# A change to a kernel

A Trainium2 kernel in Tile. Each change is traced through the code before it is run; then its result is given, and at the end why.

## The inputs

From the reference program:

~~~python
D_MODEL = 1024
BATCH = 1
SEQ = 256
DEPTH = 2
DEC_BATCH = 1
DEC_SEQ = 256
PAST_LEN = 128
MLA_HEADS = 8
MLA_Q_LORA = 384
MLA_KV_LORA = 256
MLA_NOPE = 64
MLA_ROPE = 32
MLA_V = 64
MLA_QK = MLA_NOPE + MLA_ROPE
ROPE_THETA = 10000.0
Q_BLOCK = 128
RG_WIDTH = 512
RG_BLOCKS = 8
RG_BW = RG_WIDTH // RG_BLOCKS
RG_CONV = 4
RG_C = 8.0
GDN_HEADS = 4
GDN_DK = 128
GDN_DV = 128
GDN_CONV = 4
GDN_CHUNK = 64
N_BRANCH = 3
BRANCH_WIDTH = 512
D_FF = 2816
FFN_CONV = 3
EPS = 1e-6
IN_SPLITS = (MLA_Q_LORA, MLA_KV_LORA + MLA_ROPE, RG_WIDTH, RG_WIDTH,
             GDN_HEADS * (2 * GDN_DK + GDN_DV), GDN_HEADS * GDN_DV,
             2 * GDN_HEADS, 2 * GDN_HEADS, N_BRANCH * D_MODEL)
N_IN = sum(IN_SPLITS)
kernel_name = 'hybrid_mla_rglru_gdn_encoder'
~~~

The reference program's inputs, by name, type and shape:

~~~text
x_prompt: float32 [1, 256, 1024]
x_sample: float32 [1, 256, 1024]
c_prompt: float32 [1, 1024]
c_sample: float32 [1, 1024]
ln1_g: float32 [2, 1024]
w_mod: float32 [2, 1024, 6144]
b_mod: float32 [2, 6144]
w_in: float32 [2, 1024, 6832]
mla_q_norm_g: float32 [2, 384]
mla_w_uq: float32 [2, 384, 768]
mla_kv_norm_g: float32 [2, 256]
mla_w_ukv: float32 [2, 256, 1024]
rg_conv_w: float32 [2, 4, 512]
rg_conv_b: float32 [2, 512]
rg_w_a: float32 [2, 2, 8, 64, 64]
rg_b_a: float32 [2, 2, 512]
rg_w_i: float32 [2, 2, 8, 64, 64]
rg_b_i: float32 [2, 2, 512]
rg_lam: float32 [2, 2, 512]
gdn_conv_w: float32 [2, 4, 1536]
gdn_a_log: float32 [2, 2, 4]
gdn_dt_bias: float32 [2, 2, 4]
gdn_norm_g: float32 [2, 128]
w_branch: float32 [2, 3, 512, 1024]
w_out: float32 [2, 1024, 1024]
ln2_g: float32 [2, 1024]
ffn_w_up: float32 [2, 1024, 5632]
ffn_conv_w: float32 [2, 3, 5632]
ffn_conv_b: float32 [2, 5632]
ffn_w_down: float32 [2, 2816, 1024]
final_norm_g: float32 [1024]
~~~

## The kernel

This version passes the check below. Parts that the changes do not touch are left out, as marked.

~~~python
from contextlib import ExitStack
import numpy as np
import concourse.bass as bass
import concourse.tile as tile
from concourse import mybir
F32 = mybir.dt.float32
F32R = mybir.dt.float32r
BF16 = mybir.dt.bfloat16
AF = mybir.ActivationFunctionType
ALU = mybir.AluOpType
AX = mybir.AxisListType
PSUM = bass.MemoryType.PSUM
DRAM = bass.MemoryType.DRAM
P = 128
T = 512
S = 256
DM = 1024
DEPTH = 2
NFF = 22
# ... lines 20 to 26 stand in the diff
    o += [("uq", j) for j in range(6)] + [("uk", j) for j in range(4)] + [("pad",), ("uv",)]
    o += [("gate", 0, d) for d in range(8)] + [("br", 0, d) for d in range(8)]
    o += [("close",)]
    o += gdn(1)
    o += [("x", 0), ("x", 1), ("g", 0), ("b", 0), ("x", 2), ("g", 1), ("b", 1), ("x", 3), ("g", 2)]
    o += gdn(2)
    o += [("b", 2), ("g", 3), ("b", 3)]
    for d in range(8):
        o += [("gate", 1, d), ("br", 1, d)]
        if d == 3:
            o += gdn(3)
    o += [("z", h) for h in range(4)]
    o += [("gate", 2, d) for d in range(8)] + [("br", 2, d) for d in range(8)]
    o += [("close2",), ("out3",)] + [("out", d) for d in range(3, 8)]
# ... lines 41 to 47 stand in the diff
NU = sum(SIZE[j[0]] for j in JOBS)
NCH = -(-NU // UC)
PV = {}
_n = 0
for _name, _w in [("ln1_g", 8), ("ln2_g", 8), ("b_mod", 48), ("q_norm_g", 3), ("kv_norm_g", 2),
                  ("rg_conv_w", 16), ("rg_conv_b", 4), ("rg_b_a", 8), ("rg_b_i", 8), ("rg_lam", 8),
                  ("gdn_conv_w", 48), ("gdn_norm_g", 1), ("ffn_conv_w", 132), ("ffn_conv_b", 44),
                  ("a_log", 8), ("dt_bias", 8)]:
    PV[_name] = (_n, _w)
    _n += _w
NPV = _n
CC = {}
_n = 0
for _name, _w in [("ident", 128), ("ones", 128), ("incf", 128), ("incb", 128), ("strf", 128),
# ... lines 62 to 65 left out
def constants():
    c = np.zeros((P, NCC), np.float32)
    def put(name, a):
        o, w = CC[name]
        c[:, o:o + w] = a
    m = np.arange(P)[:, None]
    i = np.arange(P)[None, :]
    put("ident", m == i)
    put("ones", 1.0)
    put("incf", m <= i)
    put("incb", m >= i)
    put("strf", m > i)
    put("strb", m < i)
# ... lines 79 to 85 left out
    put("sel", sel)
    inv = (1.0 / (np.float32(10000.0) ** (np.arange(0, 32, 2, dtype=np.float32) / np.float32(32)))).astype(np.float32)
    ang = (np.arange(S, dtype=np.float32)[None, :] * inv[:, None]).astype(np.float32)
    cos, sin = np.cos(ang), np.sin(ang)
    scale = np.float32(96.0 ** -0.5)
    rope = np.zeros((P, 3, S), np.float32)
    rope[:, 0] = np.tile(cos, (8, 1)) * scale
# ... lines 93 to 105 left out
class Event:
    def __init__(self, drv):
        self.drv, self.t = drv, None
    def set(self, delay=0.0):
        self.t = self.drv.now + delay
class Driver:
    def __init__(self):
        self.now = 0.0
        self.tasks = []
        self.spare = []
    def event(self):
        return Event(self)
    def spawn(self, gen):
        self.tasks.append([self.now, gen])
        self.poll()
# ... lines 121 to 133 left out
    def until(self, ev):
        while not self._ready(ev):
            before = self.now, len(self.tasks)
            ran = False
            for task in list(self.tasks):
                if task in self.tasks and self._ready(task[0]):
                    self._step(task, self.tasks)
                    ran = True
            if ran:
                continue
            if self.spare:
                task = self.spare[0]
                self._step(task, self.spare)
                continue
            wakes = [w[0].t if isinstance(w[0], Event) else w[0] for w in self.tasks] + [ev.t]
            wakes = [w for w in wakes if w is not None and w > self.now]
            assert wakes, "nothing to wait for"
            self.now = min(wakes)
    def drain_spare(self):
        while self.spare:
            self._step(self.spare[0], self.spare)
    def finish(self):
        while self.tasks:
            ev = self.event()
# ... lines 158 to 161 left out
class Tensor:
    def __init__(self, pe, drv):
        self.pe, self.drv = pe, drv
    def matmul(self, out, lhsT, rhs, **kw):
        n = rhs.free_size()
        if lhsT.dtype == F32:
            m = lhsT.free_size()
            t = max(4 * 0.42 * n, 1.06 * m) * (m / 128.0 if m < 128 else 1.0)
        else:
            t = max(0.42 * n, 107.0)
        self.drv.now += t * 1e-3
        return self.pe.matmul(out, lhsT, rhs, **kw)
    def transpose(self, out, in_, ident):
        self.drv.now += 0.11
        return self.pe.transpose(out, in_, ident)
def body(tc, xT, cT, wall, wmod, pvec, fng, cst, neg, rope, xinit, yT, dbg=None):
# ... lines 178 to 182 left out
def _body(es, tc, nc, xT, cT, wall, wmod, pvec, fng, cst, neg, rope, xinit, yT, dbg):
    V, A, G = nc.vector, nc.scalar, nc.gpsimd
    drv = Driver()
    PE = Tensor(nc.tensor, drv)
    depth = pvec.shape[1]
    cp = es.enter_context(tc.tile_pool(name="const", bufs=1))
    xp = es.enter_context(tc.tile_pool(name="xm", bufs=8))
    hp = es.enter_context(tc.tile_pool(name="h", bufs=1))
    wp = es.enter_context(tc.tile_pool(name="w", bufs=2))
    sp = es.enter_context(tc.tile_pool(name="small", bufs=1))
    mm = es.enter_context(tc.tile_pool(name="mm", bufs=3, space=PSUM))
    aux = es.enter_context(tc.tile_pool(name="aux", bufs=5, space=PSUM))
# ... lines 195 to 200 left out
    pv = cp.tile([P, depth, NPV], F32, name="pv")
    nc.scalar.dma_start(pv, pvec)
    fg = cp.tile([P, 8], F32, name="fg")
    nc.scalar.dma_start(fg, fng)
    csil = cp.tile([P, 8, 32], F32, name="csil")
    ident, ones = C("ident"), C("ones")
# ... lines 207 to 215 left out
    epsc = {EPS: column(EPS, "eps1"), 4 * EPS: column(4 * EPS, "eps4")}
    tiny = column(1e-30, "tiny")
    dx = [dp.tile([8, P, 32], F32, name=f"dx{i}", tag=f"dx{i}", bufs=1) for i in range(2)]
    def debug(name, ap):
        if dbg is None or name not in dbg:
            return
        o = nc.dram_tensor("dbg_" + name, tuple(ap.shape), F32, kind="ExternalOutput").ap()
        nc.sync.dma_start(o, ap)
    def mul(out, a, b, eng=None):
        (eng or V).tensor_tensor(out, a, b, ALU.mult)
    def add(out, a, b, eng=None):
        (eng or V).tensor_tensor(out, a, b, ALU.add)
    def sub(out, a, b, eng=None):
        (eng or V).tensor_tensor(out, a, b, ALU.subtract)
    def stt(out, a, s, b, op0, op1):
        V.scalar_tensor_tensor(out, a, s, b, op0, op1)
    def f32(ap):
        return ap.bitcast(F32)
    def split(x, hi, lo, pool=False):
        if pool:
            G.tensor_scalar(hi, x, 1.0, 0.0, ALU.mult, ALU.add)
        else:
            A.copy(hi, x)
        sub(lo, x, f32(hi))
    def aux_tile(shape=(P, T), name="aux"):
        return aux.tile(list(shape), F32, name=name, tag="aux")
    def bc(ap, n):
# ... lines 243 to 267 stand in the diff
            sub(wl, raw, f32(wh))
            state["piece"] = (wh, wl)
        wh, wl = state["piece"]
        o = (u % UC) * P
        state["u"] = u + 1
        return wh[:, o:o + P], wl[:, o:o + P]
    def bank():
        return mm.tile([P, T], F32, name="mm_" + state["job"], tag="mm")
    def mm3(ps, w, x, first, last):
        PE.matmul(ps, w[0], x[0], start=first, stop=False)
        PE.matmul(ps, w[0], x[1], start=False, stop=False)
        PE.matmul(ps, w[1], x[0], start=False, stop=last)
    def gemm(xs):
        ps = bank()
        for k, x in enumerate(xs):
# ... lines 283 to 336 stand in the diff
    def softplus(out, x, n):
        e = sp.tile([P, 32], F32, name="spe", tag="spe")[:, 0:n]
        z = sp.tile([P, 32], F32, name="spz", tag="spz")[:, 0:n]
        q = sp.tile([P, 32], F32, name="spq", tag="spq")[:, 0:n]
        V.tensor_scalar(e, x, -1.0, None, ALU.mult)
        V.tensor_tensor(e, e, x, ALU.min)
        A.activation(e, e, AF.Exp)
        V.tensor_scalar(z, e, 2.0, None, ALU.add)
        V.reciprocal(z, z)
        mul(z, z, e)
        mul(e, z, z)
        V.tensor_scalar(q, e, 1.0 / 19, 1.0 / 17, ALU.mult, ALU.add)
        for d in (15, 13, 11, 9, 7, 5, 3, 1):
            mul(q, q, e)
            V.tensor_scalar(q, q, 1.0 / d, None, ALU.add)
        stt(q, q, 2.0, z, ALU.mult, ALU.mult)
        stt(out, x, 0.0, q, ALU.max, ALU.add)
    def setup(l):
        def pcol(name):
            o, w = PV[name]
            return pv[:, l, o:o + w]
        d = {}
        t = sp.tile([P, 8], F32, name="p_sp", tag="p_sp", bufs=2)
        nl = sp.tile([P, 8], F32, name="p_nl", tag="p_nl", bufs=2)
# ... lines 361 to 364 left out
        t = sp.tile([P, 16], F32, name="p_hb", tag="p_hb", bufs=2)
        o, _ = PV["rg_b_a"]
        V.tensor_scalar(t, pv[:, l, o:o + 16], 0.5, None, ALU.mult)
        d["hb"] = t
        t = sp.tile([P, 1], F32, name="p_ng", tag="p_ng", bufs=2)
        V.tensor_scalar(t, pcol("gdn_norm_g"), 0.5, None, ALU.mult)
        d["ng"] = t
        t = sp.tile([P, 8], F32, name="p_ea", tag="p_ea", bufs=2)
        A.activation(t, pcol("a_log"), AF.Exp)
# ... lines 374 to 376 left out
    def conv(dst, ps, w, bias, lo):
        if bias is None:
            A.activation(dst, ps, AF.Copy, scale=w[lo])
        else:
            A.activation(dst, ps, AF.Identity, bias=bias, scale=w[lo])
        d3, p3 = halves(dst), halves(ps)
        for k in range(len(w)):
            s = k - lo
            if s < 0:
# ... lines 386 to 401 stand in the diff
            out.append((hh, hl))
            debug(f"h{which}_{k}_{l}", t)
        return out
    def square_sum(x, acc, k, pool, tag, bufs):
        if k == 0:
            A.activation(acc, x, AF.Square)
        else:
# ... lines 409 to 414 stand in the diff
        drv.until(ev)
    def run(gen):
        for _ in gen:
            pass
    xs = []
    with tc.tile_pool(name="start", bufs=1) as stp:
        negs = stp.tile([P, 2, P], F32, name="negs")
        nc.scalar.dma_start(negs, neg)
        for d in range(2):
            V.tensor_copy(negm[d], negs[:, d, :])
        zero = stp.tile([P, 8, 32], F32, name="zero")
        G.memset(zero, 0.0)
# ... lines 427 to 452 stand in the diff
        state["l"], state["u"] = l, 0
        pr = prm[l]
        def pcol(name, i=None):
            o, w = PV[name]
            return pv[:, l, o:o + w] if i is None else pv[:, l, o + i:o + i + 1]
        stack = ExitStack()
# ... lines 459 to 465 stand in the diff
        ev_cq, ev_ckv, ev_q, ev_mla = (drv.event() for _ in range(4))
        lr = {"raws": [], "acc": None}
        Kt = mp.tile([96, 8, T], F32, name="Kt", tag="Kt")
        Qt = mp.tile([96, 8, T], F32, name="Qt", tag="Qt")
        Vt = mp.tile([P, 4, T], F32, name="Vt", tag="Vt")
        rt_ = mp.tile([P, 3, S], F32, name="rope", tag="rope")
        nc.scalar.dma_start(rt_, rope)
        def rep2(ap):
            return ap.unsqueeze(1).to_broadcast([ap.shape[0], 2, S])
        def key_rope(misc):
            rk = rt_[:, 2, :]
            kr1 = mp.tile([32, T], F32, name="kr1", tag="m2", bufs=M2)
            kr2 = mp.tile([32, T], F32, name="kr2", tag="m2", bufs=M2)
            mul(halves(kr1), halves(misc[0:32]), rep2(rk[0:32]))
            mul(halves(kr2), halves(misc[32:64]), rep2(rk[32:64]))
            add(Kt[64:96, 0, :], kr1, kr2)
            for hd in range(1, 8):
                G.tensor_scalar(Kt[64:96, hd, :], Kt[64:96, 0, :], 1.0, 0.0, ALU.mult, ALU.add)
        def low_rank_in(ps, i, n, gname, out, ev):
            if i == 0:
                lr["raws"] = []
                lr["acc"] = mp.tile([P, T], F32, name="lracc", tag="m2", bufs=M2)
            t = mp.tile([P, T], F32, name="lr", tag="m2", bufs=M2)
            A.copy(t, ps)
            square_sum(t, lr["acc"], i, mp, "m2", M2)
            lr["raws"].append(t)
            if i == n - 1:
                drv.spawn(low_rank(lr["raws"], lr["acc"], n, gname, out, ev))
        def low_rank(raws, acc, n, gname, out, ev):
            yield 3.0
            r = rstd(acc, n * P, EPS)
            for i in range(n):
                stt(raws[i], raws[i], pcol(gname, i), r, ALU.mult, ALU.mult)
# ... lines 499 to 501 left out
                out.append((ch, cl))
            ev.set(8.0 + 1.8 * n)
        def query(j):
            if j == 0:
                drv.until(ev_cq)
            ps = gemm(cq)
            if j < 4:
                A.activation(Qt[0:64, 2 * j, :], ps[0:64], AF.Copy, scale=96.0 ** -0.5)
                A.activation(Qt[0:64, 2 * j + 1, :], ps[64:128], AF.Copy, scale=96.0 ** -0.5)
                return
            cosq, sinq = rep2(rt_[:, 0, :]), rep2(rt_[:, 1, :])
            a = mp.tile([P, T], F32, name="ra", tag="m2", bufs=M2)
            b = mp.tile([P, T], F32, name="rb", tag="m2", bufs=M2)
            mul(halves(a), halves(ps), cosq)
            mul(halves(b), halves(ps), sinq)
            lr["rope", j] = (a, b)
            if j == 5:
                (a, at), (b, bt) = lr["rope", 4], lr["rope", 5]
# ... lines 520 to 527 stand in the diff
            for k in range(2):
                first = unit()
                assert (state["u"] - 1) % 4 == 0
                o = ((state["u"] - 1) % UC) * P
                ws.append((state["piece"][0][:, o:o + T], state["piece"][1][:, o:o + T]))
                for _ in range(3):
                    unit()
            for t in range(4):
                ps = bank()
                sl = slice(t * P, (t + 1) * P)
                for k in range(2):
                    wh, wl = ws[k]
                    ch, cl = ckv[k]
                    PE.matmul(ps, ch[:, sl], wh, start=(k == 0), stop=False)
                    PE.matmul(ps, ch[:, sl], wl, start=False, stop=False)
                    PE.matmul(ps, cl[:, sl], wh, start=False, stop=(k == 1))
                    drv.poll()
                A.copy(Vt[:, t, :], ps)
        def attend(pairs):
            yield ev_q
            for j in pairs:
# ... lines 549 to 551 left out
                for g in range(2):
                    po = aux_tile((P, S), "att_o")
                    for e in range(2):
                        hd = 2 * j + e
                        ps = aux_tile((P, 2, S), "att_s")
                        for qb in range(2):
                            PE.matmul(ps[:, qb, :], Qt[:, hd, g * S + qb * P:g * S + (qb + 1) * P],
                                      Kt[:, hd, g * S:(g + 1) * S], start=True, stop=True)
                        st = mp.tile([P, 8], F32, name="st", tag="st", bufs=4)
                        V.tensor_reduce(st[:, 0:2], ps, AX.X, ALU.max, negate=True)
                        pt = mp.tile([P, 2, S], F32, name="pt", tag="m2", bufs=M2)
                        for qb in range(2):
                            A.activation(pt[:, qb, :], ps[:, qb, :], AF.Exp, bias=st[:, qb:qb + 1],
# ... lines 565 to 568 left out
                        yield 4.5
                        px = aux_tile((P, 2, S), "att_t")
# ... lines 571 to 576 left out
                        for kb in range(2):
                            PE.matmul(po[64 * e:64 * e + 64, :], Vt[:, 2 * g + kb, hd * 64:hd * 64 + 64],
                                      pT[:, kb, :], start=(kb == 0), stop=(kb == 1),
                                      tile_position=(0, 64 * e))
# ... lines 581 to 586 left out
        def rg_in(i):
            o, _ = PV["rg_conv_w"]
# ... lines 589 to 598 left out
        def rg_gate(i):
# ... lines 600 to 602 left out
            sq = ap.tile([P, T], F32, name="gsq", tag="rt", bufs=RT)
# ... lines 604 to 609 left out
        def rg_scan(i):
# ... lines 611 to 613 left out
            for d in range(2):
# ... lines 615 to 625 left out
                A.activation(a, s, AF.Exp, scale=-1.0)
                A.activation(s, s, AF.Tanh)
                A.activation(m, a, AF.Square)
                stt(m, m, 1.0, s, ALU.add, ALU.mult)
                f = 0 if d == 0 else S - 1
                V.memset(m[:, f::S], 1.0)
                V.memset(a[:, f::S], 0.0)
                A.activation(m, m, AF.Sqrt, bias=tiny, scale=0.0625)
                mul(u, u, m)
                if d == 0:
                    V.tensor_tensor_scan(s, a, u, 0.0, ALU.mult, ALU.add)
                else:
                    V.tensor_tensor_scan(s[:, ::-1], a[:, ::-1], u[:, ::-1], 0.0, ALU.mult, ALU.add)
                hs.append(s)
            add(hs[0], hs[0], hs[1])
            mul(xc, hs[0], gls[i])
            debug(f"org{i}_{l}", xc)
            split(xc, xh, xl, pool=True)
            o_rg.append((xh, xl))
            rev["all"] = drv.event()
            rev["all"].set(20.0)
        tg = {}
        def gate(b, d):
            ps = gemm(h)
# ... lines 650 to 654 left out
            A.activation(t, ps, AF.Tanh, scale=0.5)
            tg[b, d] = t
        def branch(b, d):
            if d == 0:
                drv.until((ev_mla, rev.get("all"), gdn.ev_o)[b])
            ps = gemm((o_mla, o_rg, gdn.o)[b])
            t = tg[b, d]
            stt(t, t, 1.0, ps, ALU.add, ALU.mult)
            if b:
                add(mixed[d], mixed[d], t)
            debug(f"mix{b}_{d}_{l}", mixed[d])
        def out_row(ps, d):
            xr = op_.tile([P, T], F32, name="xr", tag="xr", bufs=2)
            nc.scalar.dma_start(xr, xdram[:, d, :])
            t = xp.tile([P, T], F32, name="x", tag="x")
# ... lines 670 to 676 stand in the diff
        def up(ps, n):
            ow, _ = PV["ffn_conv_w"]
            j, e = n // 2, n % 2
            i = e * NFF + j
            t = fp.tile([P, T], F32, name="cv", tag="t", bufs=FT)
            conv(t, ps, [pv[:, l, ow + 44 * k + i:ow + 44 * k + i + 1] for k in range(3)],
                 pcol("ffn_conv_b", i), 1)
            uv.append(t)
            if e == 0:
                return
            sg = fp.tile([P, T], F32, name="sg", tag="t", bufs=FT)
            A.activation(sg, uv[1], AF.Tanh, scale=0.5)
            stt(sg, sg, 1.0, uv[1], ALU.add, ALU.mult)
            mul(sg, sg, uv[0])
            ah = fp.tile([P, T], F32R, name="ah", tag="ah", bufs=NFF)
            al = fp.tile([P, T], F32R, name="al", tag="al", bufs=NFF)
            split(sg, ah, al)
            acts.append((ah, al))
            uv.clear()
        last = l + 1 == depth
# ... lines 697 to 714 stand in the diff
                drv.spawn(gdn.part(k[1], ix[0], gemm(h)))
            elif k == "uq":
                query(ix[0])
            elif k == "uk":
                j = ix[0]
                if j == 0:
                    drv.until(ev_ckv)
                ps = gemm(ckv)
                A.copy(Kt[0:64, 2 * j, :], ps[0:64])
                V.tensor_copy(Kt[0:64, 2 * j + 1, :], ps[64:128])
            elif k == "pad":
                unit(), unit()
            elif k == "uv":
# ... lines 728 to 730 left out
                drv.spawn(attend((0, 1)))
                drv.spawn(attend((2, 3)))
            elif k == "gate":
                gate(*ix)
            elif k == "br":
                branch(*ix)
            elif k == "close":
                for t in range(8):
                    debug(f"K{t}_{l}", Kt[:, t, :])
                    debug(f"Q{t}_{l}", Qt[:, t, :])
                mstack.close()
                RT = 9
                ap = stack.enter_context(tc.tile_pool(name="rg", bufs=1))
                gdn.g2 = stack.enter_context(tc.tile_pool(name="g2", bufs=1))
                for hd in range(4):
                    drv.spawn(gdn.solve(hd))
            elif k == "x":
                rg_in(*ix)
            elif k == "g":
                rg_gate(*ix)
            elif k == "b":
                rg_scan(*ix)
            elif k == "z":
                hd = ix[0]
                ps = gemm(h)
                zt = ap.tile([P, T], F32, name="zt", tag="rt", bufs=RT)
                A.activation(zt, ps, AF.Tanh, scale=0.5)
                stt(zt, zt, 1.0, ps, ALU.add, ALU.mult)
                oh = ap.tile([P, T], F32R, name="goh", tag="xch", bufs=4)
                ol = ap.tile([P, T], F32R, name="gol", tag="xcl", bufs=4)
                gdn.gated(hd, zt, oh, ol)
            elif k == "close2":
                stack.close()
                ostack = ExitStack()
                op_ = ostack.enter_context(tc.tile_pool(name="outp", bufs=1))
                ms_ = []
                for d in range(8):
                    mh = op_.tile([P, T], F32R, name="mh", tag="mh", bufs=8)
                    ml = op_.tile([P, T], F32R, name="ml", tag="ml", bufs=8)
# ... lines 770 to 824 stand in the diff
                nc.sync.dma_start(yT[:, d, :], y)
        fstack.close()
class GDN:
    def __init__(self, nc, tc, env):
        self.__dict__.update(env)
        self.nc, self.tc = nc, tc
        self.heads = {}
        self.o = []
        self.ev_g, self.ev_o = self.drv.event(), self.drv.event()
        self.ev_k = [self.drv.event() for _ in range(4)]
        self.ev_on = [self.drv.event() for _ in range(4)]
        self.ev_free = [self.drv.event() for _ in range(4)]
        self.ev_a = [self.drv.event() for _ in range(4)]
        self.cw = [[self.pv[:, self.l, PV["gdn_conv_w"][0] + 12 * k + i:PV["gdn_conv_w"][0] + 12 * k + i + 1]
                    for k in range(4)] for i in range(12)]
    def gates(self, ab):
        V, A, G, PE = self.V, self.A, self.G, self.PE
        g1, C = self.g1, self.C
        yield 1.5
        ps = self.aux_tile((P, 4, 80), "gates")
# ... lines 845 to 851 left out
        V.tensor_tensor(al, ps[:, :, 64:72], dtb, ALU.add)
        A.activation(self.beta, ps[:, :, 72:80], AF.Tanh, scale=0.5)
        V.tensor_scalar(self.beta, self.beta, 0.5, 0.5, ALU.mult, ALU.add)
# ... lines 855 to 857 left out
        yield 9.0
        pc = self.aux_tile((P, 4, 16), "gates")
        for k, (m, d) in enumerate((("incf", 0), ("incb", 1), ("strf", 0), ("strb", 1))):
# ... lines 861 to 866 left out
        A.activation(ex, pc, AF.Exp)
# ... lines 868 to 878 left out
    def part(self, what, h, ps):
        V, A, G, PE = self.V, self.A, self.G, self.PE
# ... lines 881 to 885 left out
        hd = self.heads[h]
# ... lines 887 to 889 left out
        A.activation(s, c, AF.Tanh, scale=0.5)
# ... lines 891 to 901 left out
        slot = "kq".index(what)
# ... lines 903 to 919 left out
    def solve(self, h):
# ... lines 921 to 925 left out
        nc, V, A, G, PE = self.nc, self.V, self.A, self.G, self.PE
        g2, C = self.g2, self.C
        hd = self.heads[h]
# ... lines 929 to 962 left out
        at = E
        for u in range(2):
            pg = self.aux_tile((P, 2, 2, P), "gdn_gram")
            for v in range(2):
                sl = slice((2 * u + v) * P, (2 * u + v + 1) * P)
# ... lines 968 to 1016 left out
        for d in range(2):
            for t in range(4):
                for q in qs:
                    PE.matmul(pw[q, d, t, :], B[d][q, t, q], W[q, 0, d, t, :], start=True, stop=True,
                              tile_position=(q.start, q.start))
# ... lines 1022 to 1026 left out
        for d in range(2):
            for t in range(4):
                for q in qs:
                    PE.matmul(pw[q, 0, d, t, :], W[q, 1, d, t, :], vs[q, d, t, :], start=True, stop=True,
                              tile_position=(q.start, q.start))
                    PE.matmul(pw[q, 1, d, t, :], vs[q, d, t, :], W[q, 1, d, t, :], start=True, stop=True,
                              tile_position=(q.start, q.start))
# ... lines 1034 to 1037 left out
        for t in range(4):
            for p in range(2):
                a, b = qs[2 * p], qs[2 * p + 1]
                PE.matmul(pv_[b, t, :], B[0][a, t, b], W[a, 0, 0, t, :], start=True, stop=True,
                          tile_position=(a.start, b.start))
                PE.matmul(pv_[a, t, :], B[1][b, t, a], W[b, 0, 1, t, :], start=True, stop=True,
                          tile_position=(b.start, a.start))
# ... lines 1045 to 1053 left out
        py = self.aux_tile((P, 4, 32), "gdn_l32")
        for t in range(4):
            for p in range(2):
                a, b = qs[2 * p], qs[2 * p + 1]
                c = a if p else b
                PE.matmul(px[c, t, :], W[c, 1, p, t, :], vs[c, t, :], start=True, stop=True,
                          tile_position=(c.start, c.start))
                PE.matmul(py[a, t, :], vs[b, t, :], W[b, 1, 0, t, :], start=True, stop=True,
                          tile_position=(b.start, a.start))
                PE.matmul(py[b, t, :], vs[a, t, :], W[a, 1, 1, t, :], start=True, stop=True,
                          tile_position=(a.start, b.start))
# ... lines 1065 to 1079 left out
        py = self.aux_tile((P, 4, 64), "gdn_l64")
# ... lines 1081 to 1118 left out
        PE.matmul(po, self.zb, self.zb.unsqueeze(1).to_broadcast([P, 4, P]), start=True, stop=False,
                  skip_group_check=True)
# ... lines 1121 to 1128 left out
        on = g2.tile([P, T], F32, name="on", tag="on", bufs=4)
        pof = po.rearrange("p t n -> p (t n)")
        sq = g2.tile([P, T], F32, name="osq", tag="r", bufs=2)
# ... lines 1132 to 1138 left out
    def gated(self, h, zt, oh, ol):
        def task():
# ... lines 1141 to 1143 left out
            self.debug(f"ogdn{h}_{self.l}", on)
            self.split(on, oh, ol)
            self.o.append((oh, ol))
            if len(self.o) == 4:
                self.ev_o.set(9.0)
        self.drv.spawn(task())
# ... lines 1150 to 1152 left out
def pack(inp):
    f = {k: np.asarray(v) for k, v in inp.items()}
    depth = f["w_in"].shape[0]
    x = np.concatenate([f["x_prompt"][0], f["x_sample"][0]], 0)
    xT = x.T.reshape(8, P, T).transpose(1, 0, 2)
    c = np.concatenate([f["c_prompt"], f["c_sample"]], 0)
    cT = np.zeros((P, 8, 32), np.float32)
    cT[:, :, 0:2] = c.T.reshape(8, P, 2).transpose(1, 0, 2)
    wall = np.zeros((depth, NCH * UC, P, P), np.float32)
    pvec = np.zeros((P, depth, NPV), np.float32)
    wmod = np.zeros((depth, 12, 4, P, 2, T), np.float32)
    for l in range(depth):
        wi = f["w_in"][l]
        misc = np.zeros((DM, P), np.float32)
        misc[:, 0:32] = wi[:, 640:672]
        misc[:, 32:48] = wi[:, 656:672]
        misc[:, 48:64] = wi[:, 640:656]
        misc[:, 64:80] = wi[:, 3744:3760]
        seg = {"mla": _units(np.concatenate([misc, wi[:, 0:640]], 1)), "gdn": _units(wi[:, 1696:3232]),
               "x": _units(wi[:, 672:1184]), "g": _units(wi[:, 1184:1696]), "z": _units(wi[:, 3232:3744]),
               "gate": _units(wi[:, 3760:]), "out": _units(f["w_out"][l]), "down": _units(f["ffn_w_down"][l])}
        uq = f["mla_w_uq"][l].reshape(384, 8, 96)
        seg["uq"] = _units(np.concatenate([uq[:, :, 0:64].reshape(384, 512), uq[:, :, 64:80].reshape(384, P),
                                           uq[:, :, 80:96].reshape(384, P)], 1))
        ukv = f["mla_w_ukv"][l].reshape(256, 8, 128)
        seg["uk"] = _units(ukv[:, :, 0:64].reshape(256, 512))
        uv = ukv[:, :, 64:128].reshape(2, P, 4, P).transpose(0, 2, 1, 3).reshape(8, P, P)
        br = [_units(f["w_branch"][l, b]) for b in range(3)]
        up = _units(f["ffn_w_up"][l]).reshape(2, NFF, 8, P, P).transpose(1, 0, 2, 3, 4).reshape(2 * NFF, 8, P, P)
        blk = np.zeros((4, 2, 2, P, P), np.float32)
        for e, nm in enumerate(("rg_w_a", "rg_w_i")):
            w = f[nm][l].reshape(2, 4, 2, 64, 64)
            for s in range(2):
                blk[:, :, e, 64 * s:64 * s + 64, 64 * s:64 * s + 64] = w[:, :, s].transpose(1, 0, 2, 3)
        def side(w):
# ... lines 1188 to 1199 stand in the diff
                w = seg["gate"][8 * ix[0] + ix[1]]
            elif k == "br":
                w = br[ix[0]][ix[1]]
            elif k == "b":
                w = blk[ix[0]]
            elif k == "uv":
                w = uv
            elif k == "out3":
                w = side(seg["out"])
            elif k == "up3":
                w = side(up)
            elif k == "up":
                w = up[ix[0]]
            elif SIZE[k] and k != "pad":
                w = seg[k][ix[0]]
            n = SIZE[k]
            if n and k != "pad":
                wall[l, u:u + n] = w.reshape(n, P, P)
            u += n
        wmod[l] = f["w_mod"][l].reshape(4, 2, P, 12, T).transpose(3, 0, 2, 1, 4)
        def put(name, a):
            o, w = PV[name]
            pvec[:, l, o:o + w] = a
        ch = lambda v: np.asarray(v).reshape(-1, P).T
        put("ln1_g", ch(f["ln1_g"][l]))
        put("ln2_g", ch(f["ln2_g"][l]))
        put("b_mod", ch(f["b_mod"][l]))
        put("q_norm_g", ch(f["mla_q_norm_g"][l]))
        put("kv_norm_g", ch(f["mla_kv_norm_g"][l]))
        for nm in ("rg_conv_w", "rg_conv_b", "rg_b_a", "rg_b_i", "rg_lam", "gdn_conv_w", "gdn_norm_g",
                   "ffn_conv_w", "ffn_conv_b"):
            put(nm, ch(f[nm][l]))
        put("a_log", np.broadcast_to(f["gdn_a_log"][l].reshape(1, 8), (P, 8)))
        put("dt_bias", np.broadcast_to(f["gdn_dt_bias"][l].reshape(1, 8), (P, 8)))
    wall = wall.reshape(depth, NCH, UC, P, P).transpose(0, 1, 3, 2, 4).reshape(depth, NCH, P, UC * P)
    wmod = wmod.reshape(depth, 12, 4, P, 2 * T)
    fng = f["final_norm_g"].reshape(8, P).T
    return dict(xT=xT, cT=cT, wall=wall, wmod=wmod, pvec=pvec, fng=fng, **constants())
def kernel(**inputs):
# ... lines 1239 to 1242 left out
    for name, a in pack(inputs).items():
        a = np.ascontiguousarray(a)
        arrays[f"in_{name}_dram"] = a
        args.append(nc.dram_tensor(f"in_{name}_dram", a.shape, mybir.dt.from_np(a.dtype), kind="ExternalInput").ap())
    args.append(nc.dram_tensor("out_0_dram", (P, 8, T), F32, kind="ExternalOutput").ap())
# ... lines 1248 to 1252 left out
~~~

## The check

Each version is built for the chip and then run in the instruction-level simulator with its race detector on. The run must end, and the outputs must be finite and agree with the reference within bounds. A version can fail by a data race, a semaphore race, a deadlock, NaN or inf, wrong values, a read of memory that it has not written, or a refusal by the build. The simulator fills memory that was never written with NaN and refuses most reads of bytes that still belong to an earlier tile. Tile gives a tile its slot at its first write; tiles of one tag take their slots in the order in which the code first writes them, while other ready work may be reordered; a deadlock over slots is found when the kernel is built. The race detector takes semaphore waits and drains, with what follows from them, as order. Queue order serves between TensorE's matmuls and transposes, except in the row-tile case below; on another engine it does not order a compute instruction's write after an earlier compute instruction's read, whatever the distance. It also counts as data races, when nothing orders them, two engines on one PSUM bank and 32-partition quadrant, reads included; two matmuls from different row tiles of one tiling mode into one bank and quadrant; and two Pool instructions in which different Q7 cores both read or both write the same 16 partitions, the cores being counted from each operand's start partition. A wait on an engine's compute instruction covers its earlier compute instructions. Most reads of SBUF or PSUM bytes last written under another tensor's name are refused, padding included.

## Change 1, to the kernel above

~~~diff
--- before.py
+++ after.py
@@ -20,7 +20,7 @@
 EPS = 1e-6
 UC = 8
 def jobs():
-    o = [("in3",), ("q", 2), ("kv", 0), ("kv", 1)]
+    o = [("in6",)]
     def gdn(h):
         return [("gq", h), ("gk", h), ("gv", h)]
     o += gdn(0)
@@ -41,7 +41,7 @@
     o += [("up3",)] + [("up", j) for j in range(3, 2 * NFF)]
     o += [("down", d) for d in range(8)]
     return o
-SIZE = {"in3": 24, "q": 8, "kv": 8, "gq": 8, "gk": 8, "gv": 8, "uq": 3, "uk": 2, "pad": 2, "uv": 8,
+SIZE = {"in6": 48, "gq": 8, "gk": 8, "gv": 8, "uq": 3, "uk": 2, "pad": 2, "uv": 8,
         "gate": 8, "br": 4, "x": 8, "g": 8, "b": 4, "z": 8, "out3": 24, "out": 8, "up3": 24, "up": 8,
         "down": NFF, "close": 0, "close2": 0}
 JOBS = jobs()
@@ -243,25 +243,37 @@
         return ap.unsqueeze(len(ap.shape)).to_broadcast(list(ap.shape) + [n])
     def halves(ap):
         return ap.rearrange("p (g s) -> p g s", g=2)
+    def rstd_of(ps, n, eps, mulb=1.0, parts=1):
+        r = sp.tile([P, T], F32, name="rstd", tag="rn", bufs=2)
+        t = sp.tile([P, T], F32, name="rstdt", tag="rn", bufs=2)
+        w = T // parts
+        sl = [slice(i * w, i * w + w) for i in range(parts)]
+        for c in sl:
+            A.activation(r[:, c], ps[:, c], AF.Ln, bias=epsc[eps], scale=1.0 / n)
+        for c in sl:
+            A.activation(r[:, c], r[:, c], AF.Exp, scale=-0.5)
+            stt(t[:, c], ps[:, c], n * eps, r[:, c], ALU.add, ALU.mult)
+            stt(t[:, c], t[:, c], -0.5 * mulb / n, r[:, c], ALU.mult, ALU.mult)
+            stt(r[:, c], t[:, c], 1.5 * mulb, r[:, c], ALU.add, ALU.mult)
+        return r
     def rstd(sq, n, eps, mulb=1.0):
         ps = aux_tile(name="ssq")
         PE.matmul(ps, ones, sq, start=True, stop=True)
-        r = sp.tile([P, T], F32, name="rstd", tag="rn", bufs=2)
-        t = sp.tile([P, T], F32, name="rstdt", tag="rn", bufs=2)
-        A.activation(r, ps, AF.Ln, bias=epsc[eps], scale=1.0 / n)
-        A.activation(r, r, AF.Exp, scale=-0.5)
-        stt(t, ps, n * eps, r, ALU.add, ALU.mult)
-        mul(t, t, r)
-        V.tensor_scalar(t, t, -0.5 * mulb / n, 1.5 * mulb, ALU.mult, ALU.add)
-        mul(r, r, t)
-        return r
+        return rstd_of(ps, n, eps, mulb)
     NRAW = 3
     state = {"l": 0, "u": 0, "piece": None, "job": ""}
+    ahead = {}
+    def prefetch(c, l=None):
+        l = state["l"] if l is None else l
+        if (l, c) not in ahead:
+            raw = wp.tile([P, UC * P], F32, name="raw", tag="raw", bufs=NRAW)
+            nc.sync.dma_start(raw, wall[l, c])
+            ahead[l, c] = raw
     def unit():
         u = state["u"]
         if u % UC == 0:
-            raw = wp.tile([P, UC * P], F32, name="raw", tag="raw", bufs=NRAW)
-            nc.sync.dma_start(raw, wall[state["l"], u // UC])
+            prefetch(u // UC)
+            raw = ahead.pop((state["l"], u // UC))
             wh = wp.tile([P, UC * P], F32R, name="wh", tag="wh", bufs=2)
             wl = wp.tile([P, UC * P], F32R, name="wl", tag="wl", bufs=2)
             A.copy(wh, raw)
@@ -283,54 +295,60 @@
             mm3(ps, unit(), x, k == 0, k == len(xs) - 1)
             drv.poll()
         return ps
-    def gemm3(xs):
-        pss = [bank() for _ in range(3)]
+    def gemms(xs, n):
+        pss = [bank() if i < 3 else aux_tile(name="mm_" + state["job"]) for i in range(n)]
         for k, x in enumerate(xs):
             for ps in pss:
                 mm3(ps, unit(), x, k == 0, k == len(xs) - 1)
             drv.poll()
         return pss
     mods = {}
-    def mod_gen(l, which, pace, done=None):
-        if l >= depth:
-            return
+    loaded = {}
+    def preload(l, blocks, tile_of):
+        for b in blocks:
+            for k in range(0, 8, 2):
+                loaded[l, b, k] = tile_of(b, k)
+    def mod_gen(l, blocks, pace, done=None):
         if l not in mods:
             mods[l] = (sp.tile([P, 48, 2], F32, name="modT", tag="modT", bufs=2),
                        sp.tile([P, 4, 8, 2], F32, name="modA", tag="modA", bufs=2))
         modT, modA = mods[l]
-        def select(b, ev):
+        wait_sel = []
+        def select():
+            b, ev = wait_sel.pop()
             ps2 = aux_tile((P, 4, 2), "mod2")
             for i in range(4):
                 PE.matmul(ps2[:, i, :], ev[:, i * P:(i + 1) * P], C("sel"), start=True, stop=True)
             o, _ = PV["b_mod"]
-            V.tensor_tensor(modT[:, 4 * b:4 * b + 4, :], ps2, bc(pv[:, l, o + 4 * b:o + 4 * b + 4], 2), ALU.add)
-            if b % 2:
-                w = b // 2
-                m = modT[:, 8 * w:8 * w + 8, :]
-                if w in (1, 4):
-                    o, _ = PV["ln1_g" if w == 1 else "ln2_g"]
-                    stt(modA[:, 0 if w == 1 else 1], m, 1.0, bc(pv[:, l, o:o + 8], 2), ALU.add, ALU.mult)
-                if w in (2, 5):
-                    V.tensor_scalar(modA[:, 2 if w == 2 else 3], m, 0.5, None, ALU.mult)
-        for w in which:
-            for b in (2 * w, 2 * w + 1):
-                ps = aux_tile(name="mod")
-                for k2 in range(4):
-                    if pace is None:
-                        raw = state["mod_raw"].pop(0)
-                    else:
-                        raw = wp.tile([P, UC * P], F32, name="raw", tag="raw", bufs=NRAW)
-                        nc.sync.dma_start(raw, wmod[l, b, k2])
-                        yield pace
-                    for e in range(2):
-                        q = 2 * (k2 % 2) + e
-                        PE.matmul(ps[32 * q:32 * q + 32, :], csil[:, 2 * k2 + e, :],
-                                  raw[:, e * T:(e + 1) * T], start=(k2 < 2), stop=(k2 >= 2),
-                                  tile_position=(0, 32 * q))
-                ev = sp.tile([P, T], F32, name="modev", tag="modev", bufs=1)
-                A.copy(ev, ps)
-                yield 1.5
-                select(b, ev)
+            m = modT[:, 4 * b:4 * b + 4, :]
+            V.tensor_tensor(m, ps2, bc(pv[:, l, o + 4 * b:o + 4 * b + 4], 2), ALU.add)
+            w, c = b // 2, slice(4 * (b % 2), 4 * (b % 2) + 4)
+            if w in (1, 4):
+                o, _ = PV["ln1_g" if w == 1 else "ln2_g"]
+                stt(modA[:, 0 if w == 1 else 1, c], m, 1.0, bc(pv[:, l, o + c.start:o + c.stop], 2), ALU.add, ALU.mult)
+            if w in (2, 5):
+                V.tensor_scalar(modA[:, 2 if w == 2 else 3, c], m, 0.5, None, ALU.mult)
+        for b in blocks:
+            ps = aux_tile(name="mod")
+            for k in range(0, 8, 2):
+                raw = loaded.pop((l, b, k), None)
+                if raw is None:
+                    raw = wp.tile([P, UC * P], F32, name="raw", tag="raw", bufs=NRAW)
+                    nc.sync.dma_start(raw, wmod[l, b, k // 2])
+                    yield pace
+                for e in range(2):
+                    q = (k + e) % 4
+                    src = raw[e] if isinstance(raw, tuple) else raw[:, e * T:(e + 1) * T]
+                    PE.matmul(ps[32 * q:32 * q + 32, :], csil[:, k + e, :], src, start=(k < 4), stop=(k >= 4),
+                              tile_position=(0, 32 * q))
+                if k == 2 and wait_sel:
+                    select()
+                yield 0.0
+            ev = sp.tile([P, T], F32, name="modev", tag="modev", bufs=1)
+            A.copy(ev, ps)
+            wait_sel.append((b, ev))
+        yield 1.5
+        select()
         if done is not None:
             done.set(1.5)
     prm = {}
@@ -386,16 +404,16 @@
                 stt(d3[:, :, -s:], p3[:, :, :S + s], w[k], d3[:, :, -s:], ALU.mult, ALU.add)
             elif s > 0:
                 stt(d3[:, :, :S - s], p3[:, :, s:], w[k], d3[:, :, :S - s], ALU.mult, ALU.add)
-    def modulated(l, which, xs, acc, pool, tag, bufs):
-        r = rstd(acc, DM, EPS)
+    def modulated(l, which, xs, r, pool, tag, bufs):
         modT, modA = mods[l]
         out = []
         for k in range(8):
             t = pool.tile([P, T], F32, name="hn", tag=tag, bufs=bufs)
             mul(t, xs[k], r)
-            for g in range(2):
-                A.activation(t[:, g * S:(g + 1) * S], t[:, g * S:(g + 1) * S], AF.Identity,
-                             bias=modT[:, 24 * which + k, g:g + 1], scale=modA[:, which, k, g:g + 1])
+            A.activation(t[:, 0:S], t[:, 0:S], AF.Identity, bias=modT[:, 24 * which + k, 0:1],
+                         scale=modA[:, which, k, 0:1])
+            V.tensor_scalar(t[:, S:T], t[:, S:T], modA[:, which, k, 1:2], modT[:, 24 * which + k, 1:2],
+                            ALU.mult, ALU.add)
             hh = hp.tile([P, T], F32R, name=f"hh{k}", tag=f"hh{k}")
             hl = hp.tile([P, T], F32R, name=f"hl{k}", tag=f"hl{k}")
             split(t, hh, hl, pool=True)
@@ -409,6 +427,21 @@
             t = pool.tile([P, T], F32, name="sq", tag=tag, bufs=bufs)
             A.activation(t, x, AF.Square)
             add(acc, acc, t)
+    class Squares:
+        def __init__(self, pool, tag, bufs):
+            self.pool, self.tag, self.bufs = pool, tag, bufs
+            self.acc = pool.tile([P, T], F32, name="acc", tag="acc")
+        def put(self, x, k):
+            if k < 7:
+                square_sum(x, self.acc, k, self.pool, self.tag, self.bufs)
+                return
+            self.ps = aux_tile(name="ssq")
+            PE.matmul(self.ps, ones, self.acc, start=True, stop=False)
+            self.t = self.pool.tile([P, T], F32, name="sq", tag=self.tag, bufs=self.bufs)
+            A.activation(self.t, x, AF.Square)
+        def rstd(self):
+            PE.matmul(self.ps, ones, self.t, start=False, stop=True)
+            return rstd_of(self.ps, DM, EPS, 1.0, 2)
     def wait(us):
         ev = drv.event()
         ev.set(us)
@@ -427,26 +460,37 @@
         for t in dx:
             nc.scalar.dma_start(t.rearrange("t p c -> p t c"), zero)
         c_raw = stp.tile([P, 8, 32], F32, name="c_raw")
-        nc.scalar.dma_start(c_raw, cT)
+        nc.sync.dma_start(c_raw, cT)
         t1 = stp.tile([P, 8, 32], F32, name="c_t")
         A.activation(t1, c_raw, AF.Tanh, scale=0.5)
         V.tensor_scalar(t1, t1, 0.5, 0.5, ALU.mult, ALU.add)
         mul(csil, t1, c_raw)
-        acc = stp.tile([P, T], F32, name="acc", tag="acc")
-        state["mod_raw"] = []
-        for b in range(4):
-            for k2 in range(4):
-                raw = stp.tile([P, UC * P], F32, name="mraw", tag="mraw", bufs=16)
-                nc.sync.dma_start(raw, wmod[0, b, k2])
-                state["mod_raw"].append(raw)
+        def mraw(b, k):
+            raw = stp.tile([P, UC * P], F32, name="mraw", tag="mraw", bufs=16)
+            nc.sync.dma_start(raw, wmod[0, b, k // 2])
+            return raw
         for k in range(8):
             t = xp.tile([P, T], F32, name="x", tag="x")
-            nc.scalar.dma_start(t, xT[:, k, :])
+            nc.sync.dma_start(t, xT[:, k, :])
             xs.append(t)
-            square_sum(t, acc, k, stp, "t", 6)
-        run(mod_gen(0, (0, 1), None))
+        order = (0, 2, 1, 3)
+        preload(0, order[:2], mraw)
+        for c in range(NRAW):
+            prefetch(c, 0)
+        preload(0, order[2:], mraw)
+        ssq = aux_tile(name="ssq")
+        for k in range(8):
+            t = stp.tile([P, T], F32, name="sq", tag="t", bufs=6)
+            if k % 2:
+                mul(t, xs[k], xs[k])
+            else:
+                A.activation(t, xs[k], AF.Square)
+            PE.matmul(ssq, ones, t, start=(k == 0), stop=(k == 7))
+        r = rstd_of(ssq, DM, EPS, 1.0, 2)
+        run(mod_gen(0, order, 0.0))
         setup(0)
-        h = modulated(0, 0, xs, acc, stp, "t", 6)
+        h = modulated(0, 0, xs, r, stp, "t", 6)
+    drv.spawn(mod_gen(0, tuple(range(4, 10)), 3.0))
     xdram = xT
     drv.spawn(mod_gen(0, (2, 3, 4, 5), 3.0))
     for l in range(depth):
@@ -459,7 +503,7 @@
         g1 = stack.enter_context(tc.tile_pool(name="g1", bufs=1))
         mstack = ExitStack()
         mp = mstack.enter_context(tc.tile_pool(name="mla", bufs=1))
-        M2 = 7
+        M2 = 9
         gdn = GDN(nc, tc, locals())
         mixed = [None] * 8
         cq, ckv, o_mla = [], [], []
@@ -520,8 +564,8 @@
                 sub(a, a, bt)
                 add(b, b, at)
                 for hd in range(8):
-                    nc.sync.dma_start(Qt[64:80, hd, :], a[16 * hd:16 * hd + 16])
-                    nc.sync.dma_start(Qt[80:96, hd, :], b[16 * hd:16 * hd + 16])
+                    nc.scalar.dma_start(Qt[64:80, hd, :], a[16 * hd:16 * hd + 16])
+                    nc.scalar.dma_start(Qt[80:96, hd, :], b[16 * hd:16 * hd + 16])
                 ev_q.set(11.0)
         def values():
             ws = []
@@ -670,7 +714,7 @@
             for g in range(2):
                 stt(t[:, g * S:(g + 1) * S], ps[:, g * S:(g + 1) * S], modA[:, 2, d, g:g + 1],
                     xr[:, g * S:(g + 1) * S], ALU.mult, ALU.add)
-            square_sum(t, acc, d, op_, "t", 6)
+            sq.put(t, d)
             x1.append(t)
             debug(f"x1_{d}_{l}", t)
         acts, uv = [], []
@@ -697,18 +741,16 @@
         for job in JOBS:
             k, *ix = job
             state["job"] = k
-            if k == "in3":
-                misc, q0, q1 = gemm3(h)
+            if k == "in6":
+                misc, q0, q1, q2, k0, k1 = gemms(h, 6)
                 ab = g1.tile([P, T], F32, name="ab", tag="gc", bufs=2)
                 A.copy(ab[0:80], misc[0:80])
                 drv.spawn(gdn.gates(ab))
                 key_rope(misc)
-                low_rank_in(q0, 0, 3, "q_norm_g", cq, ev_cq)
-                low_rank_in(q1, 1, 3, "q_norm_g", cq, ev_cq)
-            elif k == "q":
-                low_rank_in(gemm(h), ix[0], 3, "q_norm_g", cq, ev_cq)
-            elif k == "kv":
-                low_rank_in(gemm(h), ix[0], 2, "kv_norm_g", ckv, ev_ckv)
+                for i, ps in enumerate((q0, q1, q2)):
+                    low_rank_in(ps, i, 3, "q_norm_g", cq, ev_cq)
+                for i, ps in enumerate((k0, k1)):
+                    low_rank_in(ps, i, 2, "kv_norm_g", ckv, ev_ckv)
             elif k in ("gq", "gk", "gv"):
                 if k == "gq" and ix[0] >= 2:
                     drv.until(gdn.ev_free[ix[0] - 2])
@@ -770,55 +812,76 @@
                     split(mixed[d], mh, ml)
                     ms_.append((mh, ml))
                 modT, modA = mods[l]
-                acc = op_.tile([P, T], F32, name="acc2", tag="acc2")
+                sq = Squares(op_, "t", 6)
                 x1 = []
+                def oraw(b, k):
+                    raw = op_.tile([P, UC * P], F32, name="oraw", tag="oraw", bufs=OM * 4)
+                    nc.sync.dma_start(raw, wmod[b // 12, b % 12, k // 2])
+                    return raw
+                late = (10, 11) if last else (10, 11, 12, 13)
+                OM = len(late)
+                for b in late:
+                    preload(b // 12 + l, (b % 12,), lambda _, k: oraw(b + 12 * l, k))
+                    drv.spare.append([0.0, mod_gen(b // 12 + l, (b % 12,), 0.0)])
             elif k == "out3":
-                for d, ps in enumerate(gemm3(ms_)):
+                for d, ps in enumerate(gemms(ms_, 3)):
                     out_row(ps, d)
             elif k == "out":
                 out_row(gemm(ms_), ix[0])
                 if ix[0] == 7:
-                    wait(3.0)
-                    h2 = modulated(l, 1, x1, acc, op_, "t", 6)
+                    wait(2.5)
+                    h2 = modulated(l, 1, x1, sq.rstd(), op_, "t", 6)
+                    wait(7.5)
+                    drv.drain_spare()
                     ostack.close()
                     fstack = ExitStack()
                     FT = 6
                     fp = fstack.enter_context(tc.tile_pool(name="ffn", bufs=1))
-                    wait(8.0)
             elif k == "up3":
-                for n, ps in enumerate(gemm3(h2)):
+                for n, ps in enumerate(gemms(h2, 3)):
                     up(ps, n)
                 if not last:
-                    ev_mod = drv.event()
-                    drv.spawn(mod_gen(l + 1, (0, 1, 2, 3, 4, 5), 4.0, ev_mod))
+                    drv.spawn(mod_gen(l + 1, (2, 3), 4.0))
             elif k == "up":
                 up(gemm(h2), ix[0])
             elif k == "down":
                 d = ix[0]
                 if d == 0:
-                    acc = fp.tile([P, T], F32, name="acc3", tag="acc3")
+                    sq = Squares(fp, "t", FT)
                     if not last:
                         setup(l + 1)
                         xdram = dp.tile([P, 8, T], F32, name="xdram", tag="xdram")
+                        def hraw(b, k):
+                            half = []
+                            for e in range(2):
+                                tag = ("hh%d", "hl%d")[b % 2] % (k + e)
+                                t = hp.tile([P, T], F32, name="hraw", tag=tag)
+                                nc.sync.dma_start(t, wmod[l + 1, b, k // 2][:, e * T:(e + 1) * T])
+                                half.append(t)
+                            return tuple(half)
+                        preload(l + 1, (4, 5), hraw)
                     xs = []
                 ps = gemm(acts)
                 t = x1[d]
                 for g in range(2):
                     stt(t[:, g * S:(g + 1) * S], ps[:, g * S:(g + 1) * S], modA[:, 3, d, g:g + 1],
                         t[:, g * S:(g + 1) * S], ALU.mult, ALU.add)
-                square_sum(t, acc, d, fp, "t", FT)
+                sq.put(t, d)
                 xs.append(t)
                 debug(f"x2_{d}_{l}", t)
                 if not last:
                     nc.scalar.dma_start(xdram[:, d, :], t)
+        if not last:
+            drv.spare.append([0.0, mod_gen(l + 1, (4, 5), 0.0)])
         wait(2.5)
+        r = sq.rstd()
         if not last:
-            drv.until(ev_mod)
-            h = modulated(l + 1, 0, xs, acc, fp, "t", FT)
-            wait(8.0)
+            drv.drain_spare()
+            h = modulated(l + 1, 0, xs, r, fp, "t", FT)
+            wait(7.5)
+            drv.spawn(mod_gen(l + 1, tuple(range(6, 10)), 3.0))
         else:
             drv.finish()
-            r = rstd(acc, DM, EPS)
             for d in range(8):
                 y = fp.tile([P, T], F32, name="y", tag="t", bufs=FT)
                 stt(y, xs[d], fg[:, d:d + 1], r, ALU.mult, ALU.mult)
@@ -1188,12 +1251,8 @@
             return w[:3].transpose(1, 0, 2, 3)
         u = 0
         for k, *ix in JOBS:
-            if k == "in3":
-                w = side(seg["mla"])
-            elif k == "q":
-                w = seg["mla"][1 + ix[0]]
-            elif k == "kv":
-                w = seg["mla"][4 + ix[0]]
+            if k == "in6":
+                w = seg["mla"].transpose(1, 0, 2, 3)
             elif k in ("gq", "gk", "gv"):
                 w = seg["gdn"][4 * "qkv".index(k[1]) + ix[0]]
             elif k == "gate":
~~~

### Trace

1. Hunks in order.
 - `jobs`/`SIZE`: "in6" of 48 units replaces in3, q and kv.
 - `rstd_of` split out of `rstd` (tag "rn", bufs=2); `prefetch`/`ahead` on tag "raw" (NRAW=3).
 - `gemms`: three "mm" banks plus up to three "aux" banks.
 - `mod_gen` takes blocks 0..11 rather than `which`; delayed `select` over tag "modev" (bufs=1).
 - `modulated`: takes r, and one half moves to Vector.
 - `Squares`: an open ssq bank in aux.
 - Start: mraw tiles, x loads on sync, order (0, 2, 1, 3), a new spawn of blocks 4..9.
 - M2 goes from 7 to 9; Qt DMAs move to scalar; `oraw` and `hraw` hold modulation weights; the end of the loop spawns 6..9; `pack` stores in6 in order.

2. Weight order. `gemms(h, 6)` walks k outside and n inside. `seg["mla"].transpose(1, 0, 2, 3)` puts k outside for 6 column groups, misc then 640 columns: 1 + 3 + 2 = 6. 48 units is 6 chunks, as 24+8+8+8 was, so "pad" still aligns "uv". Closed.

3. `prefetch(c, 0)` for c = 0, 1, 2 fills all three raw slots. `unit()` at u = 0, 8, 16 pops them from `ahead` by `(state["l"], u // UC)` with l = 0. At u = 24 the chunk is loaded on demand. Closed.

4. `rstd_of` algebra: t = (ps + n·eps)·r, then t·(-0.5·mulb/n)·r, then (t + 1.5·mulb)·r. This equals the old Newton step. With parts=2 the slices 0:256 and 256:512 cover r. All operands are SBUF or one PSUM input, legal for ScalarE and VectorE. Closed.

5. Blocks of `mod_gen`. m is 4 columns wide and c is 0:4 or 4:8 of the eight. For b = 9, w = 4, c = 4:8 and modA[:, 1, 4:8]. For w = 2 and 5, modA rows 2 and 3. Right. Starts: k = 0 and 2 write quadrants 0,1 and 2,3 with start; k = 4 and 6 add to them. Each quadrant sees one start. Groups in different quadrants of one bank are independent by the Trainium skill's PSUM page. Closed.

6. Coverage. Layer 0: 0..3 at start, 4..9 spawned, 10 and 11 late. Layer 1: 0 and 1 late (b = 12, 13), 2 and 3 at up3, 4 and 5 by hraw, 6..9 at loop end, 10 and 11 late as `oraw(22, k)` → `wmod[1, 10]`. The lambda runs at once, so b is current. Values are complete.

7. Space. outp gains oraw, 16 × 4096 = 65536 bytes, in layer 0. The const and small totals rest on omitted lines, so the sum cannot be formed.

8. `hraw` uses tags hh and hl, one buffer each, when the ups are done with h2; `drain_spare()` runs before `modulated` writes new hh tiles. The order closes.

9. The start hunk keeps a context line: `drv.spawn(mod_gen(0, (2, 3, 4, 5), 3.0))` stands after the added `drv.spawn(mod_gen(0, tuple(range(4, 10)), 3.0))`. Its argument used to be `which`; now it means blocks 2..5. Does that spoil values? Blocks 2..5 are rewritten with the same sums, and Tile orders these writes against readers. The values stay right. But two generators now run side by side: A (4..9) and B (2..5).

10. Shared slots for A and B: "modev" has one slot, aux five, raw three. The copy is `A.copy(ev, ps)`, but `select()` that reads ev comes only in the next block, at `if k == 2 and wait_sel`, or after the last `yield 1.5`. B's steps fall between. Code order at a block's end: evA written, B's evB written, then the next blocks' ps, then selectA. evB cannot be written until evA is released, that is after selectA. So psB1 stays in its aux bank until selectA runs, and selectA needs an aux bank for ps2, later in tag order than the next psA2 and psB2. Alone, generator A reads ev before it writes the next ev, so one slot is enough there.

11. Do the aux banks run out? During in6 the three aux banks for q2, k0, k1 are held until after the last k, since their readers `low_rank_in` follow `gemms`. With psA1 and psB1 that makes five. Each k step is 18 matmuls of 0.215 us, 3.87 us, longer than the pace of 3.0, so each poll can serve a load-and-matmul step of both generators. Whether one poll takes a task past `yield 0.0` lies in omitted driver lines.

12. If it does: polls 1..4 do k = 0, 2, 4, 6. At poll 4 evA is copied and psA1 freed, A's block 2 raw is loaded; evB waits for selectA. At poll 5 psA2 takes the freed bank, and psB2 has none: psB1 and the three in6 banks are held. B's raws of its second block, loaded at polls 4, 5 and 6, cannot be consumed. They fill the three raw slots. Chunk 5 of in6 is wanted at u = 40, in the seventh k step, after poll 6. Its raw waits for a B raw, that for psB2, that for the end of in6 (or for selectA, whose ps2 is behind psB2 in the tag), and in6 waits for chunk 5. This is a closed cycle.

13. If a poll takes one step only, a block needs eight polls, and the first blocks end with in6. The in6 banks then free. Later, psB1, psA2 and psB2 can be held together while selectA waits for ps2. Two `attend` tasks each hold att_o from e = 0 to e = 1 across `yield 4.5`: 3 + 2 = 5 banks. A ps2 written in code before the next att_s then closes a cycle too. Whether the generators still run then depends on the omitted timing, so this one is only possible.

14. Remaining places. M2 = 9: q holds an acc and three raws, kv an acc and two raws, with one square in flight: 8, within 9. `Squares` opens ssq at k = 7 and closes it in `rstd`, with mod blocks using other banks. Qt DMAs moved to the scalar queue read tiles whose waits Tile places. `modulated` on Vector uses two fp32 [P, 1] scalars in SBUF, one dtype, legal. No value fault appears.

15. Weighing. Values, weight order and coverage hold. The leftover spawn puts two interleaved `mod_gen` on a single modev slot, while in6 takes three of five aux banks. Step 12 gives a complete slot cycle, and step 13 another possible one. The forecast is a slot deadlock found at build; the residual doubt is the driver's omitted poll and the unformed outp space.

Verdict before the run: it deadlocks (chance of passing: 27 in 100).

### Result

The version deadlocked.

~~~text
DeadlockException: Deadlock detected!
Tile modev_1356 (needed by I-1357, InstTensorCopy from kernel.py::348) is waiting for a slot of tag 'modev' (without tag= or offset=, a tile's tag is its name) of pool 'small' (bufs=1); all of that tag's slots are held by modev_1351.
Tile raw_1487 (needed by I-1488, InstDMACopy from kernel.py::270) is waiting for a slot of tag 'raw' (without tag= or offset=, a tile's tag is its name) of pool 'w' (bufs=3); all of that tag's slots are held by raw_1354, raw_1405, raw_1462.
If the tiles on a line above must be live at the same time, raise bufs= for their tag or give some of them another tag.
  line 1307, in kernel: with tile.TileContext(nc) as tc:
~~~

## Trying a fix

Steps 9, 10 and 12 found this: the leftover spawn runs beside the new one. modev_1356, for the `A.copy` at line 348, waits for modev_1351; raw_1487 waits behind raw_1354, raw_1405 and raw_1462. No aux line is printed. Blocks 2..5 need only one generator.

~~~diff
--- before.py
+++ after.py
@@ -493,5 +493,4 @@
     drv.spawn(mod_gen(0, tuple(range(4, 10)), 3.0))
     xdram = xT
-    drv.spawn(mod_gen(0, (2, 3, 4, 5), 3.0))
     for l in range(depth):
         state["l"], state["u"] = l, 0
~~~

Only the generator of blocks 4..9 now runs beside in6. It reads each `ev` before writing the next, and its two banks at most join the three of in6 within aux's five. Blocks 0..3 are already made at the start, so no value is lost. The risks are an aux cycle with the attend tasks in later code, and the space of `oraw`, which cannot be totalled. Both look smaller than the fault removed. Chance of passing: 85 in 100.

The patched version passed the check.

The pass confirms that the leftover spawn was the fault, and that for the build neither feared risk, an aux cycle with the attend tasks or the space of `oraw`, arises; the patched version was not run on a chip. It does not confirm the aux link of step 12. The patch cures the fault for the check. It gives up nothing of the change: blocks 2 to 5 are still made once.

## Why change 1 failed

The rule comes from the code and the message: "modev" has one slot, so a second tile of that tag cannot be written until the reads of the first are done. The reader, `select()`, stands in the generator's next block or after the last `yield 1.5`, so the slot is held across yields. With two generators, one copy waits for a `select()` of the other that comes later in the code. The message does not say which generator is which.

The link that closes the cycle is not named. Likely the raws stay held and the matmuls ahead of the late `select()` do not run. Step 12 put a full aux tag there instead, and no aux tile is listed as waiting.

Before the change, `select(b, ev)` came one `yield 1.5` after the copy, and this was the only generator spawned there.

On a chip. The build stops while the instructions are being ordered, so no program exists and nothing reaches a chip.

The trace in hindsight. Step 10 decided it: two generators on one modev slot, with `select()` a block late. The message confirms that half. Step 12's "B's raws of its second block" filling the three slots does not fit the holders: raw_1354 is numbered between modev_1351 and modev_1356, so it is likely a raw of the generator that holds the slot. Its arithmetic holds: 3 + 1 + 1 banks, and u = 40 in the seventh k step. Steps 11 to 13 rested on the omitted `poll`. Step 13's second cycle needs both generators, so the patched version lacks it; it was not run on its own. The pass of the patched version settles for the build the outp space left open in step 7.

To carry over. When a change delays the reader of a one-slot tile across a generator's yields, check every spawn of that generator, context lines included, for a second instance that writes the same tag in between.
